# A change to a kernel

A Trainium2 kernel in raw Bass. Each change is traced through the code before it is run; then its result is given, and at the end why.

## The inputs

From the reference program:

~~~python
D_MODEL = 2048
BATCH = 1
SEQ = 256
DEPTH = 1
MIX_WIDTH = D_MODEL
ATTN_WIDTH = MIX_WIDTH // 2
LRU_WIDTH = MIX_WIDTH - ATTN_WIDTH
HEAD_DIM = 64
N_Q_HEADS = ATTN_WIDTH // HEAD_DIM
N_KV_HEADS = 4
Q_PER_KV = N_Q_HEADS // N_KV_HEADS
WINDOW = 128
BLOCK = 128
ROPE_THETA = 10000.0
LRU_BLOCK = 64
N_LRU_BLOCKS = LRU_WIDTH // LRU_BLOCK
CONV_WIDTH = 4
CONV_PAD_LEFT = 2
CONV_PAD_RIGHT = CONV_WIDTH - 1 - CONV_PAD_LEFT
LRU_C = 8.0
PEER_HEADS = 8
PEER_QDIM = 256
PEER_HALF = PEER_QDIM // 2
N_KEYS = 128
N_EXPERTS = N_KEYS * N_KEYS
PEER_TOPK = 16
PEER_CHUNK = 128
EPS = 1e-6
NEG = -1e30
Q_COLS = N_Q_HEADS * HEAD_DIM
KV_COLS = N_KV_HEADS * HEAD_DIM
IN_COLS = Q_COLS + 2 * KV_COLS + 2 * LRU_WIDTH
DEPTH_2 = 2
N_A_LAYERS = DEPTH_2 // 2
N_B_LAYERS = DEPTH_2 - N_A_LAYERS
SSD_EXPAND = 2
SSD_D_INNER = SSD_EXPAND * D_MODEL
SSD_HEAD_DIM = 64
SSD_N_HEADS = SSD_D_INNER // SSD_HEAD_DIM
SSD_N_GROUPS = 8
SSD_HEADS_PER_GROUP = SSD_N_HEADS // SSD_N_GROUPS
def setup_inputs(seed=0):
    out = dict(first_inputs(seed))
    for name, value in second_inputs(seed + 1).items():
        if name != "x":
            out[name + "_2"] = value
    return out
def setup_inputs(seed=0):
    import zlib
    import numpy as np
    out = dict(_drawn_inputs(seed))
    spreads = {}
    factors = {'sink': 8.0,
     'fwd_ba': 8.0,
     'fwd_bx': 8.0,
     'bwd_ba': 8.0,
     'bwd_bx': 8.0,
     'g_attn_out': 4.927,
     'g_lru_out': 5.356,
     'g_ffn': 8.0,
     'ada_b_2': 6.647,
     'ln_g_2': 3.938,
     'ln_b_2': 4.016,
     'a_conv_b_2': 8.0,
     'a_D_2': 8.0,
     'a_norm_g_2': 8.0}
    for name, (base, spread) in spreads.items():
        noise = np.random.default_rng([zlib.crc32(name.encode()), seed]).standard_normal(out[name].shape)
        drawn = base * np.exp(spread * noise) if base else spread * noise
        out[name] = __import__('jax').numpy.asarray(drawn.astype(out[name].dtype))
    for name, factor in factors.items():
        out[name] = (out[name] * factor).astype(out[name].dtype)
    return out
~~~

## The kernel

This version passes the check below. Parts that the changes do not touch are left out, as marked.

~~~python
from contextlib import ExitStack
import numpy as np
import concourse.bass as bass
from concourse import mybir
ALU = mybir.AluOpType
ACT = mybir.ActivationFunctionType
AX = mybir.AxisListType
F32 = mybir.dt.float32
F32R = mybir.dt.float32r
BF16 = mybir.dt.bfloat16
U32 = mybir.dt.uint32
ds = bass.ds
P = 128
S = 256
TT = S // P
D = 2048
KC = D // P
TILE = 1024
# ... lines 19 to 22 left out
QC = NQ * HD
KVC = 2 * NKV * HD
LRU = 1024
LC = LRU // P
# ... lines 27 to 46 left out
PC = Columns()
# ... lines 48 to 55 left out
CC = Columns()
# ... lines 57 to 64 left out
STREAM = [
# ... lines 66 to 70 left out
FIRST_BODY = {}
BODIES = 0
for _name, _n in STREAM:
    FIRST_BODY[_name] = BODIES
    BODIES += _n
NB = dict(STREAM)
# ... lines 77 to 90 left out
        self.eng, self.sem, self.n = eng, sem, 0
# ... lines 92 to 98 left out
    def wait(self, back=0):
# ... lines 100 to 111 left out
def build(nc, a, out):
    ctx = ExitStack()
    with ctx:
# ... lines 115 to 119 left out
        def sem(name):
            if name not in names:
                names[name] = ctx.enter_context(nc.semaphore(name))
            return names[name]
        PS = psum("PS", [P, 8, 512])
        X = sb("X", [P, TT, D])
# ... lines 126 to 137 left out
        xt_hi, xt_lo = xt[:, :, 0, :], xt[:, :, 1, :]
        raw = sb("raw", [P, 4, TILE])
        w_hi = sb("w_hi", [P, 4, TILE], F32R)
        w_lo = sb("w_lo", [P, 4, TILE], F32R)
# ... lines 142 to 146 left out
        pc = sb("pc", [P, PC.n])
        gain = sb("gain", [P, KC])
        diag = sb("diag", [P, TT, P])
        xtmp = sb("xtmp", [P, 2, S])
        second_half = xtmp
        stat = sb("stat", [P, 16])
        silu_c = sb("silu_c", [P, KC])
        mod = sb("mod", [P, 96])
        ident = cc[:, CC["ident"]:CC["ident"] + P]
        ones = cc[:, CC["ones"]:CC["ones"] + P]
        mixer = ExitStack()
        rr = sb("rr", [P, 2, LC, S], F32, mixer)
        convT = sb("convT", [P, LC, S], F32, mixer)
        gateT = sb("gateT", [P, LC, S], F32, mixer)
# ... lines 161 to 163 left out
        sm = sb("sm", [P, 8, 3, 4], F32, mixer)
# ... lines 165 to 174 left out
        wbd = sb("wbd", [P, 4, LC, P], F32, gating)
        gating.close()
        qn = sb("qn", [P, TT, QC], F32, mixer)
        kvn = sb("kvn", [P, TT, KVC], F32, mixer)
# ... lines 179 to 221 left out
        row = sb("row", [P, D], F32, final)
# ... lines 223 to 283 left out
        last = ExitStack()
# ... lines 285 to 293 left out
        after_q.close()
        raw_loaded = [sem(f"raw_loaded{u}") for u in range(4)]
        hi_done, lo_done, tile_used = sem("hi_done"), sem("lo_done"), sem("tile_used")
        stage_hi_done, stage_lo_done = sem("stage_hi_done"), sem("stage_lo_done")
        consts_loaded, params_loaded = sem("consts_loaded"), sem("params_loaded")
# ... lines 299 to 305 stand in the diff
        z_bank = (7, 4)
        SCORES_AT = (3, 5, 7, 9, 10, 12, 13, 14)
        TURN_AT = tuple(s + 2 for s in SCORES_AT)
# ... lines 309 to 314 stand in the diff
        POOL_BODIES = 12
        GATE_UNITS = [(kind, pair) for kind in (0, 2, 1, 3) for pair in range(LC // 2)]
# ... lines 317 to 340 left out
        def rotate_keys(eng, link, tt):
            rotate(eng, link, tt, kvn[:, tt, 0:NKV * HD], NKV, [kdup[:, tt, :, r, :] for r in range(2)])
        def tile_source(name, j, u, half=0):
            if name[:-1] == "up":
                return a["u_emb"][4 * j + (2 * EB * int(name[-1]) + u)]
            if name[:-1] == "down":
                return a["v_emb"][8 * j + (2 * (EB * int(name[-1]) + u - EB * half) + half)]
# ... lines 348 to 357 stand in the diff
                    sp.wait_ge(lo_done, 4 * (j + FIRST_BODY[name]) + u - 3)
                sp.dma_start(raw[:, u, :], tile_source(name, j, u, half)).then_inc(raw_loaded[u], 16)
            for name, n in STREAM:
# ... lines 361 to 366 left out
                if name == "xbc":
# ... lines 368 to 370 left out
                    sp.wait_ge(sem("decay_done"), 1)
                    sp.dma_start(decay_kept, dts[:, 1, :]).then_inc(sem("decay_stored"), 16)
                    with sp.Fori(10, n) as j:
                        for u in range(4):
                            weight(name, j, u)
                    continue
                start = 0
# ... lines 378 to 383 stand in the diff
                        weight(name, j, u)
            for n, (tt, columns) in enumerate(((0, slice(0, TILE)), (0, slice(TILE, D)), (1, slice(0, TILE)),
                                               (1, slice(TILE, TILE + 512)), (1, slice(TILE + 512, D)))):
                sp.wait_ge(sem("out_ready"), n + 1)
                sp.dma_start(out[:, tt, columns], X[:, tt, columns]).then_inc(sem("stored"), 16)
            sp.wait_ge(sem("stored"), 80)
        @block.gpsimd
        def _(pool):
            pool.memset(wbd[:, :, :, :], 0.0).then_inc(sem("bd_zero"), 1)
            pool.wait_ge(sem("bd_zero"), 1)
            pool.wait_ge(lo_done, 4)
            pool.dma_start(cw[:, :], a["cw"]).then_inc(sem("window_loaded"), 16)
            pool.dma_start(sinkb[:, :], a["sink"].partition_broadcast(P)).then_inc(sem("window_loaded"), 16)
            for kind in range(4):
                for half in range(2):
                    pool.dma_start(wbd[64 * half:64 * half + 64, kind, :, 64 * half:64 * half + 64],
                                   a["gate_w"][kind, half]).then_inc(sem("bd_loaded"), 16)
            def low(body, u):
                pool.wait_ge(hi_done, 4 * body + u + 1)
                pool.tensor_tensor(w_lo[:, u, :], raw[:, u, :], w_hi[:, u, :].bitcast(F32), ALU.subtract)\
                    .then_inc(lo_done, 1)
            def lows(name, start=0, end=None):
                if start == 0:
                    pool.wait_ge(lo_done, 4 * (FIRST_BODY[name] + 1))
# ... lines 408 to 473 left out
        def _(pe):
            def three(o, w_h, w_l, x_h, x_l, start, stop):
                pe.matmul(o, w_h, x_h, start=start, stop=False, skip_group_check=True)
                pe.matmul(o, w_h, x_l, start=False, stop=False, skip_group_check=True)
                return pe.matmul(o, w_l, x_h, start=False, stop=stop, skip_group_check=True)
            def spare_products(n, bank, x=xt_hi[:, KC - 1, :]):
                for _ in range(n):
                    pe.matmul(PS[:, bank, 0:S], x[:, 0:P], x, start=True, stop=True,
                              skip_group_check=True)
# ... lines 483 to 489 left out
            def wide_block(name, j, b):
                for h in range(2):
                    u = 2 * b + h
                    pe.wait_ge(lo_done, 4 * j + (4 * FIRST_BODY[name] + u + 1))
# ... lines 494 to 497 left out
            def block_product(name, j, b, o, source=(xt_hi, xt_lo)):
                for h in range(2):
                    u = 2 * b + h
                    pe.wait_ge(lo_done, 4 * j + (4 * FIRST_BODY[name] + u + 1))
                    for k in range(8):
                        w = slice(k * P, k * P + P)
                        last = three(o, w_hi[:, u, w], w_lo[:, u, w],
                                     source[0][:, 8 * h + k, :], source[1][:, 8 * h + k, :],
                                     h == 0 and k == 0, h == 1 and k == 7)
                    last.then_inc(tile_used, 1)
            def channel_blocks(name, free, before):
                with pe.Fori(0, NB[name]) as j:
# ... lines 510 to 531 stand in the diff
                    if c % 4 == 0:
                        pe.wait_ge(sem("rows_scaled"), 4 * n + c // 4 - 3)
                        pe.wait_ge(sem("rows_scaled_too"), 4 * n + c // 4 - 3)
                    if c >= 6:
                        pe.wait_ge(xt_lo_done, KC * n + c - 5)
                    for tt in range(TT):
                        last = pe.transpose(turned_at(name, c)[:, tt * P:tt * P + P], rows[:, tt, c * P:c * P + P], ident)
                    last.then_inc(xt_turned, 1)
                def chunk_products(c):
                    h = c // 8
                    if c % 8 == 0:
                        pe.wait_ge(lo_done, 4 * FIRST_BODY[name] + h + 3)
                    pe.wait_ge(xt_lo_done, KC * n + c + 1)
# ... lines 545 to 580 left out
            def token_columns(tiles, body0, bank0, kpt, after=None, source=(xt_hi, xt_lo)):
                n = 16 // kpt
                for i in range(n):
                    pe.wait_ge(lo_done, tiles + (body0 * 4 + i + 1))
                    for kk in range(kpt):
                        k = i * kpt + kk
                        for tt in range(TT):
                            for g in range(2 // kpt):
# ... lines 589 to 592 left out
                                pe.matmul(o, source[0][:, k, t], w_hi[:, u, c:c + 512], start=k == 0, stop=False)
                                pe.matmul(o, source[1][:, k, t], w_hi[:, u, c:c + 512], start=False, stop=False)
                                last = pe.matmul(o, source[0][:, k, t], w_lo[:, u, c:c + 512],
                                                 start=False, stop=k == KC - 1)
# ... lines 597 to 620 stand in the diff
                pe.wait_ge(dve_free, 2 + DVE_BLOCKS["rec"] + 2 * pair + 2)
                if n >= 2:
                    pe.wait_ge(sem("unit_read"), n - 1)
                for c in range(2):
                    last = pe.matmul(PS[:, 6 + n % 2, c * S:c * S + S], wbd[:, kind, 2 * pair + c, :],
# ... lines 626 to 634 left out
            def gate_half(s):
                b, h = divmod(s, 2)
# ... lines 637 to 643 stand in the diff
                    last = three(PS[:, 2 + b % 2, 0:S], w_hi[:, s % 4, w], w_lo[:, s % 4, w],
                                 xt_hi[:, 8 * h + k, :], xt_lo[:, 8 * h + k, :], h == 0 and k == 0, h == 1 and k == 7)
                last.then_inc(tile_used, 1)
            def turn_heads():
                pe.wait_ge(sem("q_out"), 2)
# ... lines 649 to 690 left out
            for s in range(16):
# ... lines 692 to 694 left out
                if s in VALUES_AT:
                    values(VALUES_AT.index(s))
                if s in TURN_AT:
# ... lines 698 to 704 stand in the diff
            spare_products(8, 7)
            values(7)
# ... lines 707 to 712 left out
            def out_tile(t, rows=range(TT)):
                half, m = t // 16, t % 16
                pe.wait_ge(lo_done, 4 * FIRST_BODY["w_out"] + t + 1)
                if half == 0:
                    pe.wait_ge(sem("y_low"), m + 1)
                for tt in rows:
                    for g in range(2):
                        o = PS[:, 4 * half + 2 * tt + g, :]
                        t_, c = slice(tt * P, tt * P + P), slice(g * 512, g * 512 + 512)
                        pe.matmul(o, y_hi[:, m, t_], w_hi[:, t % 4, c], start=m == 0, stop=False,
                                  skip_group_check=True)
                        pe.matmul(o, y_lo[:, m, t_], w_hi[:, t % 4, c], start=False, stop=False,
                                  skip_group_check=True)
                        last = pe.matmul(o, y_hi[:, m, t_], w_lo[:, t % 4, c], start=False, stop=m == 15,
                                         skip_group_check=True)
                return last
            spare_products(22, 7)
            pe.wait_ge(sem("rstd_done"), 2)
            for c in range(LC):
                for tt in range(TT):
                    last = pe.matmul(PS[:, 4 + c // 2, (c % 2) * S + tt * P:(c % 2) * S + tt * P + P],
# ... lines 734 to 740 stand in the diff
                    pe.wait_ge(sem("lru_root"), 1)
                out_tile(t).then_inc(tile_used, 1)
# ... lines 743 to 752 left out
            pe.wait_ge(act_free, 2 + ACT_BLOCKS["w_pq"])
            wide_blocks("w_pq", sem("halves_added"), WIDE["w_pq"])
            pe.wait_ge(sem("keys_loaded"), 16)
            def score_keys(tt):
                if tt == 0:
                    pe.wait_ge(sem("halves_added"), 2 + WIDE["w_pq"] + 16)
# ... lines 759 to 818 left out
            def down_tile(name, j, u, half, start=False, stop=False, last_block=None, rows=(1, 0)):
                pe.wait_ge(lo_done, 4 * (j + FIRST_BODY[name]) + u + 1)
                pe.wait_ge(stage_lo_done, 4 * j + (CHUNKS[name] + u + 1))
                for tt in rows:
                    if tt == 0 and last_block:
                        pe.wait_ge(act_free, last_block)
                    for g in range(2):
                        o = PS[:, 4 * half + 2 * tt + g, :]
                        t, c = slice(tt * P, tt * P + P), slice(g * 512, g * 512 + 512)
                        pe.matmul(o, st(st_hi, st2_hi, u)[:, t], w_hi[:, u, c], start=start, stop=False,
                                  skip_group_check=True)
                        pe.matmul(o, st(st_lo, st2_lo, u)[:, t], w_hi[:, u, c], start=False, stop=False,
                                  skip_group_check=True)
                        last = pe.matmul(o, st(st_hi, st2_hi, u)[:, t], w_lo[:, u, c], start=False, stop=stop,
                                         skip_group_check=True)
# ... lines 834 to 1020 left out
            wide_blocks("k2", sem("halves_added"), WIDE["k2"])
# ... lines 1022 to 1069 left out
            def head_values(h):
# ... lines 1071 to 1076 left out
                for g in range(DG):
                    for kt in range(2):
                        last = pe.matmul(PS[:, 7, P:2 * P], pT2[:, 3 + 2 * g + kt, :],
                                         v2n[:, kt, h * P + g * 1024:h * P + g * 1024 + P],
                                         start=g == 0 and kt == 0, stop=g == DG - 1 and kt == 1,
                                         skip_group_check=True)
# ... lines 1083 to 1101 left out
            def out_tile(i, rows=range(TT)):
# ... lines 1103 to 1105 left out
                for k in range(2):
                    chunk = 2 * pair + k
                    for tt in rows:
                        o, t, c = PS[:, 2 * part + tt, :], slice(tt * P, tt * P + P), slice(k * 512, k * 512 + 512)
                        pe.matmul(o, o_hi[:, chunk, t], w_hi[:, i % 4, c], start=chunk == 0, stop=False,
                                  skip_group_check=True)
                        pe.matmul(o, o_lo[:, chunk, t], w_hi[:, i % 4, c], start=False, stop=False,
                                  skip_group_check=True)
                        last = pe.matmul(o, o_hi[:, chunk, t], w_lo[:, i % 4, c], start=False, stop=chunk == DH - 1,
                                         skip_group_check=True)
# ... lines 1116 to 1132 left out
        def _(act):
            def high(body, u, first=False):
                act.wait_ge(raw_loaded[u], 16 * (body + 1))
                if not first:
                    act.wait_ge(tile_used, 4 * body + u - 3)
                act.activation(w_hi[:, u, :], raw[:, u, :], ACT.Copy).then_inc(hi_done, 1)
# ... lines 1139 to 1141 left out
            def wide_bodies(name):
                for b in range(2):
                    act.wait_ge(tile_used, 4 * FIRST_BODY[name] + 2 * b + 2)
                    half_out(name, b, b, PAIR_BANKS[name][b]).then_inc(sem("half_out"), 1)
                    act.sem_inc(act_free, 1)
                    high(FIRST_BODY[name] + 1, b + 1)
                high(FIRST_BODY[name] + 1, 3)
                with act.Fori(1, NB[name]) as j:
                    for u in range(4):
                        if u % 2 == 1:
                            act.wait_ge(tile_used, 4 * (j + FIRST_BODY[name]) + u + 1)
                            half_out(name, 2 * j + u // 2, u // 2).then_inc(sem("half_out"), 1)
                            act.sem_inc(act_free, 1)
                        high(j + FIRST_BODY[name] + 1, u)
            def bodies(name, evac=None, start=0, n=None, last=False):
                n = NB[name] if n is None else n
                with act.Fori(start, start + n) as j:
                    for u in range(4):
                        if not last:
                            high(j + FIRST_BODY[name] + 1, u)
# ... lines 1162 to 1173 stand in the diff
                    act.activation(rows[:, 0, columns], X[:, 0, columns], ACT.Copy, scale=stat[:, 12:13])\
                        .then_inc(sem("rows_scaled"), 1)
            def high_ahead(name, c):
                if c == 14:
                    high(FIRST_BODY[name] + 1, 0)
            def balanced(name, scale, bias, ahead):
                n = TURNS[name]
                for c in range(KC):
                    ahead(c)
                    act.wait_ge(xt_turned, KC * n + c + 1)
                    if c % 2:
                        if c > 1:
                            act.wait_ge(xt_lo_done, KC * n + c - 1)
                        act.activation(xtmp[:, 1, :], turned_at(name, c), ACT.Identity, scale=scale[:, c:c + 1],
                                       bias=bias[:, c:c + 1]).then_inc(sem("xt_full"), 1)
                    act.activation(xt_hi[:, c, :], turned_at(name, c), ACT.Identity, scale=scale[:, c:c + 1],
                                   bias=bias[:, c:c + 1]).then_inc(xt_hi_done, 1)
            def root(o, i, scale, eps):
                return act.activation(o, i, ACT.Sqrt, scale=scale, bias=pc[:, PC[eps]:PC[eps] + 1])
            def first_root():
                act.activation(stat[:, 10:11], stat[:, 11:12], ACT.Sqrt)
# ... lines 1195 to 1215 stand in the diff
                for c in range(2):
                    x, i = PS[:, 6 + n % 2, c * S:c * S + S], 2 * pair + c
                    b = kind * LC + i
                    if kind % 2 == 0:
                        last = act.activation(rr[:, kind // 2, i, :], x, ACT.Sigmoid,
# ... lines 1221 to 1224 left out
            def decays(step):
# ... lines 1226 to 1228 left out
                if step % (2 * LC) < LC:
                    act.activation(aa[:, dr, c, :], rr[:, dr, c, :], ACT.Exp,
                                   scale=spl[:, 7, dr * LC + c:dr * LC + c + 1]).then_inc(sem("decay_taken"), 1)
                else:
                    if c == 0:
                        act.wait_ge(sem("decay_taken"), LC * (dr + 1))
                    last = act.activation(rr[:, dr, c, :], rr[:, dr, c, :], ACT.Tanh,
                                          scale=spl[:, 6, dr * LC + c:dr * LC + c + 1])
# ... lines 1237 to 1245 left out
                    for step in range(4 * i - 32, 4 * i - 28):
                        decays(step)
# ... lines 1248 to 1255 stand in the diff
                if i in (3, 6):
                    dr = i // 6
                    act.wait_ge(sem("one_minus_done"), dr + 1)
# ... lines 1259 to 1277 stand in the diff
                last.then_inc(sem("probs_done"), 1)
            def turned_probs(n):
# ... lines 1280 to 1282 left out
                act.activation(pT[:, :, :].rearrange("p c s -> p (c s)"), PS[:, 4:6, :].rearrange("p b n -> p (b n)"),
                               ACT.Copy).then_inc(sem("pT_done"), 1)
# ... lines 1285 to 1289 left out
            for s in range(16):
                gate_half(s)
                if s == 2:
# ... lines 1293 to 1295 left out
                    act.activation(kT[:, :, :].rearrange("p c s -> p (c s)"),
                                   PS[:, 0:2, :].rearrange("p b n -> p (b n)"), ACT.Copy).then_inc(sem("qkT_done"), 1)
                    act.wait_ge(sem("window_loaded"), 32)
                    act.wait_ge(sem("qkT_done"), 2)
                    act.activation(PS[:, 7, 0:NQ], sinkb[:, :], ACT.Copy).then_inc(sem("sinks_out"), 1)
# ... lines 1301 to 1311 left out
            root(stat[:, 2:4], stat[:, 0:2], 1.0 / QC, "eps").then_inc(sem("rms_root"), 1)
            for c in range(LC):
# ... lines 1314 to 1320 stand in the diff
                act.wait_ge(sem("y_lru_done"), c + 1)
                act.activation(y_hi[:, LC + c, :], convT[:, c, :], ACT.Copy).then_inc(sem("y_high"), 1)
            f = FIRST_BODY["w_out"] + 1
            def half_squares(tt, half, before=0):
                act.wait_ge(sem("x_half"), before + 2 * half + tt + 1)
                act.activation(PS[:, 2 * tt:2 * tt + 2, :].rearrange("p b n -> p (b n)"),
                               X[:, tt, half * TILE:half * TILE + TILE], ACT.Square,
                               accum_out=stat[:, 14 * half + tt:14 * half + tt + 1]).then_inc(sem("x_squared"), 1)
            for t in range(30):
                high(f + t // 4, t % 4)
                if t == 1:
                    act.wait_ge(sem("y_mixed"), 1)
                    act.activation(rr[:, 1, :, :], convT[:, :, :], ACT.Square).then_inc(sem("lru_squared"), 1)
# ... lines 1334 to 1346 left out
            act.wait_ge(sem("rstd_done"), 3)
            for c in range(KC):
# ... lines 1349 to 1351 left out
                act.activation(xt_hi[:, c, :], turned_at("w_pq", c), ACT.Identity,
                               scale=pc[:, PC["g_ffn"] + c:PC["g_ffn"] + c + 1]).then_inc(xt_hi_done, 1)
# ... lines 1354 to 1360 left out
                act.wait_ge(tile_used, 4 * FIRST_BODY["up0"] + 2 * tt + 2)
# ... lines 1362 to 1437 left out
            act.wait_ge(sem("rstd_done"), 4)
# ... lines 1439 to 1560 left out
            for t in range(48):
# ... lines 1562 to 1564 left out
                if 27 <= t < 27 + KC:
# ... lines 1566 to 1569 left out
                    act.activation(xt2_hi[:, c, :], PS[:, 4 + c % 4, 0:S], ACT.Identity,
                                   scale=mod[:, 64 + c:65 + c], bias=mod[:, 48 + c:49 + c]).then_inc(xt_hi_done, 1)
# ... lines 1572 to 1623 left out
        def _(dve):
            link = Chain(dve, dve_link)
            def low(body, u):
                dve.wait_ge(hi_done, 4 * body + u + 1)
                dve.tensor_tensor(w_lo[:, u, :], raw[:, u, :], w_hi[:, u, :].bitcast(F32), ALU.subtract)\
                    .then_inc(lo_done, 1)
# ... lines 1630 to 1641 left out
            def halves_added(name, o, i, b, bank=None):
                dve.wait_ge(sem("half_out"), i + (WIDE[name] + 1))
                link(dve.tensor_tensor(o, PS[:, b if bank is None else bank, 0:S], second_half[:, b, :], ALU.add))
# ... lines 1645 to 1657 stand in the diff
                    dve.tensor_scalar(rows[:, 1, columns], X[:, 1, columns], stat[:, 13:14], None, ALU.mult)\
                        .then_inc(sem("rows_scaled_too"), 1)
            def balanced(name, scale, bias, ahead):
                n = TURNS[name]
                for c in range(KC):
                    ahead(c)
                    if c % 2 == 0:
                        dve.wait_ge(xt_hi_done, KC * n + c + 1)
                        if c:
                            dve.wait_ge(xt_lo_done, KC * n + c - 1)
                        link(dve.tensor_scalar(xtmp[:, 0, :], turned_at(name, c), scale[:, c:c + 1], bias[:, c:c + 1],
                                               ALU.mult, ALU.add))
                    else:
                        dve.wait_ge(sem("xt_full"), 8 * (n - 2) + c // 2 + 1)
                        dve.wait_ge(xt_hi_done, KC * n + c + 1)
                    dve.tensor_tensor(xt_lo[:, c, :], xtmp[:, c % 2, :], xt_hi[:, c, :].bitcast(F32), ALU.subtract)\
                        .then_inc(xt_lo_done, 1)
# ... lines 1675 to 1679 left out
                last.then_inc(sem("rstd_done"), 1)
            def row_scales(n):
                dve.wait_ge(sem("rms_root"), n + 2)
                dve.reciprocal(stat[:, 12:14], stat[:, 2:4]).then_inc(sem("rstd_done"), 1)
                dve.wait_ge(sem("rstd_done"), n + 2)
            def softplus_parts(o, x, e, t1, t2, t3, twin=None):
                def first():
# ... lines 1687 to 1706 left out
            def convolve(o, src, weight, centre, bias=None):
# ... lines 1708 to 1711 left out
                for t in range(4):
                    d = t - centre
                    if d < 0:
                        link(dve.scalar_tensor_tensor(o[:, -d:S], src[:, 0:S + d], weight(t), o[:, -d:S], ALU.mult, ALU.add))
                    if d > 0:
                        link(dve.scalar_tensor_tensor(o[:, 0:S - d], src[:, d:S], weight(t), o[:, 0:S - d], ALU.mult, ALU.add))
# ... lines 1718 to 1738 stand in the diff
            link(dve.tensor_scalar(half_b[:, :], pc[:, PC["gate_b"]:PC["gate_b"] + 4 * LC], 0.5, None, ALU.mult))
            link(dve.tensor_scalar(spl[:, 6, :], spl[:, 5, :], 8.0, None, ALU.mult))
            dve.tensor_scalar(spl[:, 7, :], spl[:, 5, :], -8.0, None, ALU.mult).then_inc(sem("spl_done"), 1)
            bodies("rec", recurrent, 1, NB["rec"] - 1)
# ... lines 1743 to 1774 left out
            def queries_rotated(tt):
                dve.wait_ge(sem("q_out"), tt + 1)
                rotate_queries(dve, link, tt)
# ... lines 1778 to 1785 stand in the diff
            for i in range(8):
                low(f + i // 4, i % 4)
# ... lines 1788 to 1791 left out
            def maxima(n):
# ... lines 1793 to 1806 left out
                dve.tensor_scalar(sm[:, n, 0, :], sm[:, n, 0, :], -1.0, None, ALU.mult).then_inc(sem("max_done"), 1)
            def head_rows(n):
# ... lines 1809 to 1811 left out
                link(dve.reciprocal(sm[:, n, 1, :], sm[:, n, 1, :]))
                dve.wait_ge(sem("pv_done"), n + 1)
                o = yn[:, tt, g * S:(g + 1) * S].rearrange("p (i r d) -> p r i d", i=2, r=2)
                dve.tensor_tensor(o, PS[:, 6, 0:S].rearrange("p (r i d) -> p r i d", r=2, i=2),
                                  sm[:, n, 1, :].rearrange("p (r i) -> p r i", r=2).unsqueeze(3)
# ... lines 1817 to 1822 stand in the diff
                    head_rows(VALUES_AT.index(s))
                if s in SCORES_AT:
# ... lines 1825 to 1830 stand in the diff
            for c in range(LC):
                dve.wait_ge(sem("y_high"), 2 * (c // 2) + 2)
                dve.scalar_tensor_tensor(y_lo[:, c, :], PS[:, 4 + c // 2, (c % 2) * S:(c % 2) * S + S],
                                         pc[:, PC["g_attn"] + c:PC["g_attn"] + c + 1],
                                         y_hi[:, c, :].bitcast(F32), ALU.mult, ALU.subtract).then_inc(sem("y_low"), 1)
            dve.wait_ge(sem("gate_done"), 1)
            dve.tensor_tensor(convT[:, :, :], rr[:, 0, :, :], gateT[:, :, :], ALU.mult).then_inc(sem("y_mixed"), 1)
# ... lines 1838 to 1870 left out
            dve.wait_ge(sem("x_squared"), 6)
# ... lines 1872 to 1880 left out
                dve.scalar_tensor_tensor(xt_lo[:, c, :], turned_at("w_pq", c), pc[:, PC["g_ffn"] + c:PC["g_ffn"] + c + 1],
                                         xt_hi[:, c, :].bitcast(F32), ALU.mult, ALU.subtract).then_inc(xt_lo_done, 1)
# ... lines 1883 to 2042 left out
            def down_stage(quarter, n_before=0, spreading=False, sums=None, products=True, next_spread=None, more=False):
# ... lines 2044 to 2059 left out
                first = 1 if spreading else 3
# ... lines 2061 to 2114 left out
            dve.wait_ge(sem("x_squared"), 10)
# ... lines 2116 to 2133 left out
            def convolved_body(j, banks=(0, 1)):
                for b in range(2):
# ... lines 2136 to 2139 left out
                    convolve(cbuf[:, b, :], PS[:, banks[b], 0:S], lambda t: pc[:, ds(4 * i + (PC["a_conv_w"] + t), 1)], 3)
                    dve.sem_inc(dve_free, 1)
                    dve.sem_inc(sem("conv_done"), 1)
            def rows_scaled(tt):
                dve.wait_ge(sem("rows_loaded"), 16)
# ... lines 2145 to 2151 stand in the diff
            link(dve.tensor_scalar(dtt[:, 1, :], PS[hp, 2, 0:S], pc[hp, PC["dt_bias"]:PC["dt_bias"] + 1], None, ALU.add))
            dve.scalar_tensor_tensor(dtt[:, 0, :], dtt[:, 1, :], -1.0, dtt[:, 1, :], ALU.mult, ALU.min).then_inc(sem("dt_abs"), 1)
# ... lines 2154 to 2156 left out
            first, second = softplus_parts(dts[:, 0, :], dtt[:, 1, :], dtp[:, 0, :], dtt[:, 0, :], dtp[:, 2, :], dtt[:, 2, :],
# ... lines 2158 to 2203 left out
            def gate(c):
# ... lines 2205 to 2288 left out
            A_PARTS = ((0, 1024, 0, 2), (1024, 512, 4, 1), (1536, 512, 6, 1))
            def part_product(part, tt):
                first, n, bank, step = A_PARTS[part]
# ... lines 2292 to 2583 left out
    pc = np.zeros((P, PC.n), f)
# ... lines 2585 to 2648 left out
~~~

## The check

Each version is built for the chip and then run in the instruction-level simulator with its race detector on. The run must end, and the outputs must be finite and agree with the reference within bounds. A version can fail by a data race, a semaphore race, a deadlock, NaN or inf, wrong values, a read of memory that it has not written, or a refusal by the build. The simulator fills memory that was never written with NaN and refuses most reads of bytes that still belong to an earlier tile.

## Change 1, to the kernel above

~~~diff
--- before.py
+++ after.py
@@ -299,7 +299,7 @@
         x_loaded = [sem(f"x_loaded{tt}") for tt in range(TT)]
         xt_turned, xt_hi_done, xt_lo_done = sem("xt_turned"), sem("xt_hi_done"), sem("xt_lo_done")
         act_free, dve_free = sem("act_free"), sem("dve_free")
-        ACT_BLOCKS = {"gate": 0, "w_pq": 8, "up0": 24, "up1": 56, "up2": 88, "up3": 120, "z": 152, "k2": 184, "q2": 208}
+        ACT_BLOCKS = {"w_pq": 0, "up0": 16, "up1": 48, "up2": 80, "up3": 112, "z": 144, "k2": 176, "q2": 200}
         DVE_BLOCKS = {"rec": 0, "xbc": 8}
         WIDE = {"w_pq": 0, "xbc": 16, "k2": 64}
         CHUNKS = {"down0": 0, "down1": 64, "down2": 128, "down3": 192, "a_out": 256}
@@ -309,6 +309,7 @@
         PROBS_AT = SCORES_AT[:1] + tuple(max(s, t) for s, t in zip(SCORES_AT[1:], TURN_AT))
         VALUES_AT = tuple(t + 1 for t in TURN_AT)
         ROWS_AT = {0: (0, 1), 3: (2,), 6: (3,)}
+        FIRST_TILES_AT = (4, 8, 13)
         PAIR_BANKS = {"w_pq": (6, 7), "xbc": (5, 6), "k2": (6, 7)}
         TURN_BANKS = {"w_pq": (0, 1, 2, 3, 4, 5), "xbc": (0, 1, 2, 3, 4, 7), "k2": (0, 1, 2, 3, 4, 5)}
         TURNS = {"w_pq": 1, "xbc": 2, "k2": 3}
@@ -348,10 +349,10 @@
             return a[name][4 * j + u]
         @block.sync
         def _(sp):
-            sp.dma_start(X[:, 0, :], a["x"][:, 0, :]).then_inc(x_loaded[0], 16)
-            sp.dma_start(pc[:, :], a["pc"]).then_inc(params_loaded, 16)
-            sp.dma_start(X[:, 1, :], a["x"][:, 1, :]).then_inc(x_loaded[1], 16)
             sp.dma_start(cc[:, :], a["cc"]).then_inc(consts_loaded, 16)
+            for tt in range(TT):
+                sp.dma_start(X[:, tt, :], a["x"][:, tt, :]).then_inc(x_loaded[tt], 16)
+            sp.dma_start(pc[:, 0:KC], a["pc"][:, 0:KC]).then_inc(params_loaded, 16)
             def weight(name, j, u, half=0):
                 first = name == STREAM[0][0] and type(j) is int
                 if not first:
@@ -378,6 +379,8 @@
                 if name == STREAM[0][0]:
                     for u in range(4):
                         weight(name, 0, u)
+                        if u == 0:
+                            sp.dma_start(pc[:, KC:], a["pc"][:, KC:]).then_inc(params_loaded, 16)
                     start = 1
                 with sp.Fori(start, n) as j:
                     for u in range(4):
@@ -510,22 +513,29 @@
                     for b in range(2):
                         pe.wait_ge(free, 2 * j + before + b + 1)
                         block_product(name, j, b, PS[:, b, 0:S])
-            def first_blocks():
-                for h in range(2):
-                    pe.wait_ge(lo_done, 4 * FIRST_BODY["rec"] + h + 1)
-                    for k in range(8):
-                        pe.wait_ge(xt_lo_done, max(8 * h + k, 8) + 1)
-                        w = slice(k * P, k * P + P)
-                        last = three(PS[:, 0, 0:S], w_hi[:, h, w], w_lo[:, h, w],
-                                     xt_hi[:, 8 * h + k, :], xt_lo[:, 8 * h + k, :],
-                                     h == 0 and k == 0, h == 1 and k == 7)
-                    last.then_inc(tile_used, 1)
-                pe.wait_ge(dve_free, DVE_BLOCKS["rec"] + 2)
-                block_product("rec", 0, 1, PS[:, 1, 0:S])
-                with pe.Fori(1, NB["rec"]) as j:
-                    for b in range(2):
-                        pe.wait_ge(dve_free, 2 * j + DVE_BLOCKS["rec"] + b + 1)
-                        block_product("rec", j, b, PS[:, b, 0:S])
+            def first_turn(c, tt):
+                last = pe.transpose(PS[:, 1 + c % 7, tt * P:tt * P + P], X[:, tt, c * P:c * P + P], ident)
+                if tt == 1:
+                    last.then_inc(xt_turned, 1)
+            def first_block():
+                for k in range(KC):
+                    if k % 8 == 0:
+                        pe.wait_ge(lo_done, 4 * FIRST_BODY["rec"] + k // 8 + 1)
+                    pe.wait_ge(xt_lo_done, k + 1)
+                    w = slice(k % 8 * P, k % 8 * P + P)
+                    last = three(PS[:, 0, 0:S], w_hi[:, k // 8, w], w_lo[:, k // 8, w], xt_hi[:, k, :], xt_lo[:, k, :],
+                                 k == 0, k == KC - 1)
+                    if k % 8 == 7:
+                        last.then_inc(tile_used, 1)
+                    if k + 7 < KC:
+                        for tt in range(TT):
+                            first_turn(k + 7, tt)
+            def spread_rstd():
+                pe.wait_ge(sem("rstd_done"), 1)
+                for tt in range(TT):
+                    last = pe.matmul(PS[:, 2, tt * P:tt * P + P], ones, diag[:, tt, :], start=True, stop=True,
+                                     skip_group_check=True)
+                last.then_inc(sem("rstd_spread"), 1)
             def turned_pair(name, rows):
                 n = TURNS[name]
                 def turn_chunk(c):
@@ -597,24 +607,25 @@
                     last.then_inc(tile_used, 1)
                     if after:
                         after(i)
-            def first_turn():
-                for c in range(KC):
-                    if c >= 8:
-                        pe.wait_ge(xt_lo_done, c - 7)
-                    for tt in range(TT):
-                        last = pe.matmul(PS[:, c % 8, tt * P:tt * P + P], X[:, tt, c * P:c * P + P], diag[:, tt, :],
-                                         start=True, stop=True)
-                    last.then_inc(xt_turned, 1)
             pe.wait_ge(sem("bd_zero"), 1)
-            for _ in range(9):
-                pe.matmul(PS[:, 7, 0:S], wbd[:, 0, 0, :], wbd[:, 0, 0:2, :].rearrange("p a b -> p (a b)"),
-                          start=True, stop=True, skip_group_check=True)
+            def zero_products(n):
+                for _ in range(n):
+                    pe.matmul(PS[:, 0, 0:S], wbd[:, 0, 0, :], wbd[:, 0, 0:2, :].rearrange("p a b -> p (a b)"),
+                              start=True, stop=True, skip_group_check=True)
+            zero_products(4)
             pe.wait_ge(consts_loaded, 16)
             for tt in range(TT):
                 pe.wait_ge(x_loaded[tt], 16)
-            pe.wait_ge(sem("rstd_done"), 1)
-            first_turn()
-            first_blocks()
+                for c in range(7):
+                    first_turn(c, tt)
+                zero_products(4 - 2 * tt)
+            first_block()
+            block_product("rec", 0, 1, PS[:, 1, 0:S])
+            spread_rstd()
+            with pe.Fori(1, NB["rec"]) as j:
+                for b in range(2):
+                    pe.wait_ge(dve_free, 2 * j + DVE_BLOCKS["rec"] + b + 1)
+                    block_product("rec", j, b, PS[:, b, 0:S])
             pe.wait_ge(sem("bd_loaded"), 128)
             def gate_unit(n):
                 kind, pair = GATE_UNITS[n]
@@ -637,7 +648,7 @@
                 if h == 0 and b < 2:
                     pe.wait_ge(sem("q_out"), 2)
                 elif h == 0:
-                    pe.wait_ge(act_free, ACT_BLOCKS["gate"] + b + 1)
+                    pe.wait_ge(sem("gate_scaled"), b - 1)
                 pe.wait_ge(lo_done, 4 * FIRST_BODY["gate"] + s + 1)
                 for k in range(8):
                     w = slice(k * P, k * P + P)
@@ -698,7 +709,7 @@
                     turn_probs(TURN_AT.index(s))
                 if s in SCORES_AT:
                     scores(SCORES_AT.index(s))
-            pe.wait_ge(act_free, 2 + ACT_BLOCKS["gate"] + 7)
+            pe.wait_ge(sem("gate_scaled"), 7)
             spare_products(16, 2)
             values(6)
             turn_probs(7)
@@ -734,7 +745,7 @@
                                      yn[:, tt, c * P:c * P + P], diag[:, tt, :], start=True, stop=True)
                 if c % 2:
                     last.then_inc(sem("y_turned"), 1)
-            pe.wait_ge(act_free, 2 + ACT_BLOCKS["gate"] + 8)
+            pe.wait_ge(sem("gate_scaled"), 8)
             pe.wait_ge(sem("scores_read"), 8)
             for t in range(30):
                 if t == 16:
@@ -1162,12 +1173,6 @@
                         if evac and u % 2 == 1:
                             act.wait_ge(tile_used, 4 * (j + FIRST_BODY[name]) + u + 1)
                             evac(2 * j + u // 2, u // 2)
-            def first_turned(ahead):
-                for c in range(KC):
-                    ahead(c)
-                    act.wait_ge(xt_turned, c + 1)
-                    act.activation(xt_hi[:, c, :], PS[:, c % 8, 0:S], ACT.Identity,
-                                   scale=pc[:, PC["g_mix"] + c:PC["g_mix"] + c + 1]).then_inc(xt_hi_done, 1)
             def scaled_rows(name, rows, c):
                 for piece in ROWS_AT.get(c, ()):
                     columns = slice(piece * 512, piece * 512 + 512)
@@ -1195,21 +1200,29 @@
             act.sem_inc(act_free, 2)
             act.wait_ge(sem("root_operand"), 1)
             first_root()
-            for tt in range(TT):
+            def first_squares(tt):
                 act.wait_ge(x_loaded[tt], 16)
-                act.activation(PS[:, 0:4, :].rearrange("p b n -> p (b n)"), X[:, tt, :], ACT.Square,
+                act.activation(rr[:, 0, :, :].rearrange("p c s -> p (c s)"), X[:, tt, :], ACT.Square,
                                accum_out=stat[:, tt:tt + 1]).then_inc(sem("x_squared"), 1)
-                act.wait_ge(sem("x_squared"), tt + 1)
+            first_squares(0)
             act.wait_ge(params_loaded, 16)
+            for c in range(KC):
+                if c in FIRST_TILES_AT:
+                    high(0, FIRST_TILES_AT.index(c), first=True)
+                act.wait_ge(xt_turned, c + 1)
+                act.activation(xt_hi[:, c, :], PS[:, 1 + c % 7, 0:S], ACT.Identity,
+                               scale=pc[:, PC["g_mix"] + c:PC["g_mix"] + c + 1]).then_inc(xt_hi_done, 1)
+            high(0, 3, first=True)
+            act.wait_ge(sem("x_squared"), 1)
+            first_squares(1)
+            act.wait_ge(params_loaded, 32)
+            act.wait_ge(sem("x_squared"), 2)
             root(stat[:, 2:4], stat[:, 0:2], 1.0 / D, "eps").then_inc(sem("rms_root"), 1)
-            def first_high(c):
-                if c % 4 == 2:
-                    high(0, c // 4, first=True)
-            first_turned(first_high)
             act.wait_ge(sem("lam_ready"), 1)
             act.activation(spl[:, 1, :], spl[:, 1, :], ACT.Exp).then_inc(sem("lam_exp"), 1)
             bodies("rec")
             act.wait_ge(sem("spl_done"), 1)
+            act.wait_ge(sem("rstd_done"), 1)
             def gate_unit(n):
                 kind, pair = GATE_UNITS[n]
                 act.wait_ge(sem("unit_done"), n + 1)
@@ -1248,8 +1261,8 @@
             act.wait_ge(tile_used, 4 * f + 12)
             act.wait_ge(sem("unit_done"), 16)
             for tt in range(TT):
-                act.activation(qn[:, tt, :], PS[:, 2 + 2 * tt:4 + 2 * tt, :].rearrange("p b n -> p (b n)"), ACT.Copy)\
-                    .then_inc(sem("q_out"), 1)
+                act.activation(qn[:, tt, :], PS[:, 2 + 2 * tt:4 + 2 * tt, :].rearrange("p b n -> p (b n)"), ACT.Copy,
+                               scale=stat[:, 12 + tt:13 + tt]).then_inc(sem("q_out"), 1)
             f = FIRST_BODY["kv"] + 1
             for i in range(8):
                 high(f + i // 4, i % 4)
@@ -1259,19 +1272,16 @@
                     act.activation(rr[:, dr, :, :], rr[:, dr, :, :], ACT.Sqrt,
                                    bias=pc[:, PC["tiny"]:PC["tiny"] + 1]).then_inc(sem("root_done"), 1)
             act.wait_ge(tile_used, 4 * f + 4)
-            act.activation(kvn[:, :, :], PS[:, 0:2, :], ACT.Copy).then_inc(sem("kv_out"), 1)
+            for tt in range(TT):
+                act.activation(kvn[:, tt, :], PS[:, tt, :], ACT.Copy, scale=stat[:, 12 + tt:13 + tt])\
+                    .then_inc(sem("kv_out"), 1)
             def gate_half(s):
-                b, h = divmod(s, 2)
                 high(FIRST_BODY["gate"] + s // 4 + 1, s % 4)
-                if h == 0:
-                    return
-                act.wait_ge(tile_used, 4 * FIRST_BODY["gate"] + s + 1)
-                act.activation(gateT[:, b, :], PS[:, 2 + b % 2, 0:S], ACT.Copy).then_inc(act_free, 1)
             def probs(n):
                 act.wait_ge(sem("max_done"), n + 1)
                 if n:
                     act.wait_ge(sem("p_turned"), n)
-                act.activation(sm[:, n, 1, :], sm[:, n, 1, :], ACT.Exp).then_inc(sem("sink_exp"), 1)
+                act.activation(sm[:, n, 1, :], sm[:, n, 1, :], ACT.Exp)
                 for i in range(4):
                     last = act.activation(pr[:, i, :], sc[:, i, :], ACT.Exp, bias=sm[:, n, 0, i:i + 1],
                                           accum_out=sm[:, n, 2, i:i + 1])
@@ -1314,7 +1324,7 @@
                 act.wait_ge(sem("y_turned"), c // 2 + 1)
                 act.activation(y_hi[:, c, :], PS[:, 4 + c // 2, (c % 2) * S:(c % 2) * S + S], ACT.Copy,
                                scale=pc[:, PC["g_attn"] + c:PC["g_attn"] + c + 1]).then_inc(sem("y_high"), 1)
-            act.wait_ge(act_free, 2 + ACT_BLOCKS["gate"] + 8)
+            act.wait_ge(sem("gate_scaled"), 8)
             flat_gate = gateT[:, :, :].rearrange("p c s -> p (c s)")
             act.activation(flat_gate, flat_gate, ACT.Gelu_apprx_tanh).then_inc(sem("gate_done"), 1)
             def recurrent_high(c):
@@ -1645,13 +1655,6 @@
                 dve.sem_inc(sem("halves_added"), 1)
             def banks(first, n):
                 return PS[:, first:first + n, :].rearrange("p b n -> p (b n)")
-            def first_turned(ahead):
-                for c in range(KC):
-                    ahead(c)
-                    dve.wait_ge(xt_hi_done, c + 1)
-                    dve.scalar_tensor_tensor(xt_lo[:, c, :], PS[:, c % 8, 0:S], pc[:, PC["g_mix"] + c:PC["g_mix"] + c + 1],
-                                             xt_hi[:, c, :].bitcast(F32), ALU.mult, ALU.subtract)\
-                        .then_inc(xt_lo_done, 1)
             def scaled_rows(name, rows, c):
                 for piece in ROWS_AT.get(c, ()):
                     columns = slice(piece * 512, piece * 512 + 512)
@@ -1718,21 +1721,29 @@
             dve.memset(stat[:, 11:12], 1.0).then_inc(sem("root_operand"), 1)
             dve.sem_inc(dve_free, 2)
             dve.sem_inc(sem("halves_added"), 2)
+            dve.wait_ge(params_loaded, 16)
+            for c in range(KC):
+                if c in FIRST_TILES_AT:
+                    low(0, FIRST_TILES_AT.index(c))
+                dve.wait_ge(xt_hi_done, c + 1)
+                dve.scalar_tensor_tensor(xt_lo[:, c, :], PS[:, 1 + c % 7, 0:S], pc[:, PC["g_mix"] + c:PC["g_mix"] + c + 1],
+                                         xt_hi[:, c, :].bitcast(F32), ALU.mult, ALU.subtract).then_inc(xt_lo_done, 1)
+            low(0, 3)
             dve.wait_ge(consts_loaded, 16)
-            dve.wait_ge(params_loaded, 16)
+            dve.wait_ge(params_loaded, 32)
             row_norms(1)
-            def first_low(c):
-                if c % 4 == 3:
-                    low(0, c // 4)
-            first_turned(first_low)
+            rstd_row = xtmp[:, 1, :]
+            dve.wait_ge(sem("rstd_spread"), 1)
+            link(dve.tensor_copy(rstd_row, PS[:, 2, 0:S]))
             lam = pc[:, PC["lam"]:PC["lam"] + 2 * LC]
             link(dve.tensor_scalar(spl[:, 0, :], lam, -1.0, None, ALU.mult))
             dve.scalar_tensor_tensor(spl[:, 1, :], lam, -1.0, lam, ALU.mult, ALU.min).then_inc(sem("lam_ready"), 1)
             def recurrent(i, b):
+                link(dve.tensor_tensor(PS[:, b, 0:S], PS[:, b, 0:S], rstd_row, ALU.mult))
                 convolve(one(convT, i), PS[:, b, 0:S], lambda t: pc[:, ds(4 * i + (PC["conv_w"] + t), 1)], 2,
                          pc[:, ds(i + PC["conv_b"], 1)])
                 dve.sem_inc(dve_free, 1)
-            recurrent.links = 4
+            recurrent.links = 5
             bodies("rec", recurrent, 0, 1)
             dve.wait_ge(sem("lam_exp"), 1)
             softplus(spl[:, 5, :], spl[:, 0, :], spl[:, 1, :], spl[:, 2, :], spl[:, 3, :], spl[:, 4, :])
@@ -1778,8 +1789,8 @@
             kv_work = {0: lambda: decay_squares(1), 1: lambda: one_minus(1), 2: lambda: queries_rotated(0),
                        4: lambda: queries_rotated(1)}
             def keys_rotated():
-                dve.wait_ge(sem("kv_out"), 1)
                 for tt in range(TT):
+                    dve.wait_ge(sem("kv_out"), tt + 1)
                     rotate_keys(dve, link, tt)
                 dve.sem_inc(sem("rope_done"), 1)
             kv_work[6] = keys_rotated
@@ -1817,6 +1828,10 @@
                                   .to_broadcast([P, 2, 2, HD]), ALU.mult).then_inc(sem("attn_out"), 1)
             def both_directions():
                 link(dve.tensor_tensor(rr[:, 0, :, :], rr[:, 0, :, :], rr[:, 1, :, :], ALU.add))
+            def gate_out(b):
+                dve.wait_ge(tile_used, 4 * FIRST_BODY["gate"] + 2 * b + 2)
+                dve.tensor_tensor(gateT[:, b, :], PS[:, 2 + b % 2, 0:S], rstd_row, ALU.mult)\
+                    .then_inc(sem("gate_scaled"), 1)
             gate_work = {3: lambda: scan(0), 5: lambda: drive(1), 7: lambda: scan(1), 8: both_directions}
             for s in range(16):
                 if s in VALUES_AT:
@@ -1825,6 +1840,8 @@
                     maxima(SCORES_AT.index(s))
                 if s in gate_work:
                     gate_work[s]()
+                if s % 2:
+                    gate_out(s // 2)
             head_rows(6)
             head_rows(7)
             row_norms(2)
@@ -2145,7 +2162,7 @@
                 dve.wait_ge(sem("rows_scaled"), 8)
                 dve.wait_ge(sem("rows_scaled_too"), 8)
                 dve.wait_ge(xt_turned, 3 * KC)
-                dve.tensor_tensor(X[:, tt, :], X[:, tt, :], row[:, :], ALU.mult).then_inc(sem("x3_done"), 1)
+                dve.tensor_tensor(X[:, tt, :], X[:, tt, :], row[:, :], ALU.mult)
             hp = slice(0, SHEADS)
             convolved_body(0, PAIR_BANKS["xbc"])
             dve.wait_ge(sem("dt_product"), 1)
~~~

### Trace

**Step 1. Hunks in order.**
- ACT_BLOCKS: "gate" is dropped and every base falls by 8. FIRST_TILES_AT = (4, 8, 13).
- SP: `cc` loads first, then both X halves, then `pc[:, 0:KC]` on `params_loaded`. `pc[:, KC:]`, also on `params_loaded`, follows weight tile 0.
- PE: raw X is transposed into banks 1..7, and `first_block` interleaves products in bank 0. `spread_rstd` uses bank 2. The gate waits become `gate_scaled`.
- ACT: squares go into `rr[:, 0]`, chunks read bank 1 + c%7, and the root comes late. q and kv copies are scaled by `stat[:, 12 + tt]`. The gate copy and the `sink_exp` increment go.
- DVE: new first loop, `rstd_row = xtmp[:, 1, :]`, scaling in `recurrent` with 5 links, `kv_out` counted per tt, `gate_out`, and `x3_done` removed.

**Step 2. Parameter loads.** The two transfers are `sp.dma_start(pc[:, 0:KC], ...).then_inc(params_loaded, 16)` and `sp.dma_start(pc[:, KC:], ...).then_inc(params_loaded, 16)`. Between them stands only `weight(name, 0, 0)`. There `first` is true (STREAM[0] with an int j), so the `lo_done` wait is skipped, and the rest is one more `dma_start`. Can both be in flight together? SP waits on nothing between them, so yes. ACT and DVE both execute `wait_ge(params_loaded, 16)`, and the total is 32. Up to 16 engines add 1 each as they finish, so 10 from the first load plus 6 from the second reach 16 while some of the first load has not landed. The Trainium skill's DMA page gives this case: two DMAs in flight that share one semaphore can fill each other's count, and completion is not FIFO per issuing engine. Where k < 16, the sequencer also posts its 16 − k at once.

Does another wait order the two? ACT passed only `x_loaded[0]`, which belongs to a different DMA. DVE passed nothing related. Neither wait holds back SP's second issue. The suspicion stands: the wait at 16 can be met by different increments. The wait at 32 is sound, since it needs both in full.

**Step 3. Other partial DMA waits, for contrast.** `window_loaded` has two increments and is awaited at 32. `bd_loaded` is awaited at 128 after eight DMAs. `stored` is awaited at 80 after five. `x_loaded` has one semaphore per half. In the old code `params_loaded` had a single DMA. The partial wait is therefore new here. Whether g_mix occupies columns 0..15 of `pc` is in lines left out.

**Step 4. Transpose banks.** Chunks 0..6 fill banks 1..7. Inside `first_block`, trip k = 0 waits `xt_lo_done` 1 and then writes chunk 7 to bank 1. DVE increments that after its own read of chunk 0, which followed `xt_hi_done` 1, so ACT has read it too. Trip k = 5 refills bank 6 with chunk 12 after count 6. Trip k = 8 writes chunk 15 into bank 2 after count 9, so chunk 8 is finished. Bank 0 holds the accumulation alone, started at k = 0, and the zero products precede it on PE. `ident` is covered by `consts_loaded`, and X by `x_loaded`.

**Step 5. Can the first section deadlock?** PE k = 0 needs `lo_done` 1. DVE provides it at c = 4, after chunks 0..3, which PE turned beforehand. PE k = 8 needs `lo_done` 2, from DVE at c = 8. That needs chunk 8, turned at k = 1. Tiles 2 and 3 come at c = 13 and after the loop, and only the second block needs them. ACT's matching `high` calls stand at the same c. The cycle does not exist.

**Step 6. Removed `dve_free` wait before block 1.** It writes bank 1, whose last occupant is chunk 14. Trip k = 15 waited `xt_lo_done` 16, which closes it. `spread_rstd` writes bank 2, last held by chunk 15, and the same count covers it. DVE copies it after `rstd_spread`. For j = 1, b = 0 the wait is `dve_free` 3: initial 2 plus one release.

**Step 7. Squares.** `rr[:, 0]` is 8·256 = 2048 elements per partition, matching X. The second write waits `x_squared` 1. The root waits for 2 and for `params_loaded` 32, so eps has landed. Later gate units write `rr` from the same engine, after that wait.

**Step 8. Numerics.** xt is now X·g_mix, without rstd. `recurrent` multiplies bank b by the token row before convolving. q and kv rows take the per-partition factor, and gate channels take `rstd_row`. All four projections regain the factor. The in-place multiply has one PSUM input and one SBUF input in fp32, which is legal. ACT waits `rstd_done` 1 before using `stat[:, 12:14]`. No printed line overwrites `xtmp[:, 1, :]` before `gate_out(7)`.

**Step 9. Gate.** At b = 2, PE waits `gate_scaled` 1, meaning bank 2 from b = 0 was read. At b = 7 it waits 6, so b = 5 has left bank 3. The spare products in bank 2 wait 7, which covers b = 6. DVE's `gate_out(b)` at s = 2b + 1 needs only PE halves through s, and earlier DVE work needs PE steps of at most s. The whole-gate GELU waits for 8.

**Step 10. Removed increments.** The sink exponential is followed on ACT, a strict FIFO engine, by the operation carrying `probs_done`. No printed line waits on `sink_exp` or `x3_done`, and the lines that might are left out. `kv_out` is awaited at tt + 1, and compute increments arrive in order. ACT_BLOCKS falling by 8 matches the eight removed gate increments: `w_pq` goes from 8 to 0.

**Step 11. Weighing.** The bank reuse, the order of the prologue and the arithmetic hold in the printed lines. One fault is found: `params_loaded` receives two unordered DMAs while two engines wait at 16. It is met at the very start, on every schedule in which the race detector asks which increments may satisfy that wait. The unprotected read of the gain columns is its consequence. The forecast is a report of a semaphore race.

Verdict before the run: it fails with a semaphore race (chance of passing: 17 in 100).

### Result

The version failed with a semaphore race.

~~~text
SemaphoreRace: Activation (I-13711) waits for semaphore $110 params_loaded >= 16, which can be met by SP (I-55) (incremented it to 16) and also by SP (I-57) (incremented it to 32): on hardware the wait may pass after either.
~~~

## Trying a fix

Step 2 found this fault: SP's I-55 and I-57 both increment `params_loaded`, so Activation's I-13711 can pass `>= 16` on a mixture of them. DVE's wait at 16 has the same slip. The gain columns need their own semaphore; `params_loaded` then counts only the remaining columns, to 16.

~~~diff
--- before.py
+++ after.py
@@ -353,5 +353,5 @@
             for tt in range(TT):
                 sp.dma_start(X[:, tt, :], a["x"][:, tt, :]).then_inc(x_loaded[tt], 16)
-            sp.dma_start(pc[:, 0:KC], a["pc"][:, 0:KC]).then_inc(params_loaded, 16)
+            sp.dma_start(pc[:, 0:KC], a["pc"][:, 0:KC]).then_inc(sem("mix_gain_loaded"), 16)
             def weight(name, j, u, half=0):
                 first = name == STREAM[0][0] and type(j) is int
@@ -1206,5 +1206,5 @@
                                accum_out=stat[:, tt:tt + 1]).then_inc(sem("x_squared"), 1)
             first_squares(0)
-            act.wait_ge(params_loaded, 16)
+            act.wait_ge(sem("mix_gain_loaded"), 16)
             for c in range(KC):
                 if c in FIRST_TILES_AT:
@@ -1216,5 +1216,5 @@
             act.wait_ge(sem("x_squared"), 1)
             first_squares(1)
-            act.wait_ge(params_loaded, 32)
+            act.wait_ge(params_loaded, 16)
             act.wait_ge(sem("x_squared"), 2)
             root(stat[:, 2:4], stat[:, 0:2], 1.0 / D, "eps").then_inc(sem("rms_root"), 1)
@@ -1722,5 +1722,5 @@
             dve.sem_inc(dve_free, 2)
             dve.sem_inc(sem("halves_added"), 2)
-            dve.wait_ge(params_loaded, 16)
+            dve.wait_ge(sem("mix_gain_loaded"), 16)
             for c in range(KC):
                 if c in FIRST_TILES_AT:
@@ -1731,5 +1731,5 @@
             low(0, 3)
             dve.wait_ge(consts_loaded, 16)
-            dve.wait_ge(params_loaded, 32)
+            dve.wait_ge(params_loaded, 16)
             row_norms(1)
             rstd_row = xtmp[:, 1, :]
~~~

Each semaphore now receives one DMA and is awaited at its full 16, so no other increment can satisfy either wait. ACT and DVE still wait for both loads before using eps and the later parameters, and the split loads remain. One more semaphore is used. The remaining risks are a `g_mix` outside columns 0 to 15, or a left-out wait on `sink_exp` or `x3_done` that the first error hid. A pass is likely. Chance of passing: 84 in 100.

The patched version passed the check.

The pass confirms separate full-count waits for the two parameter loads. The patch cures the fault and keeps the split and the overlap of the loads; it costs one more semaphore. Both engines' waits at 16 were mended, and the printed lines show no other place. The run also met neither remaining risk of the forecast, though it proves no hunk alone, and the patched version was not run on a chip.

## Why change 1 failed

The deciding rule is in the message and in the Trainium skill's page on DMA bandwidth and descriptors: the engines of a DMA finish independently, so with two DMAs in flight on one semaphore a count of 16 need not mean that the first has landed. In the original kernel one DMA loaded all of `pc`, so 16 was the full count. By that page a chip could be harmed too: ACT and DVE could read gain columns that have not landed.

The trace in hindsight. The forecast of the trace was right, and step 2 decided it.

Step 2 also says "ACT passed only `x_loaded[0]`". ACT had first passed `act.wait_ge(sem("root_operand"), 1)` as well, which does not order the loads either.

Step 5 says "That needs chunk 8, turned at k = 1". `low(0, 1)` stands before the wait of c = 8, so only chunks 0..7 are needed, and chunk 7 is turned at k = 0. The absence of a cycle still holds.

Step 9's claim on "earlier DVE work" and step 10's on unseen waiters rested on left-out lines. The patched version keeps those changes and passed, which settles them for the simulator only.

To carry over. When one DMA is split into two that increment the same semaphore, check whether any wait asks for less than the sum while both can be in flight. Such a wait does not show that the first has landed.
